# A change to a kernel

A Trainium2 kernel in Tile. Each change is traced through the code before it is run; then its result is given, and at the end why.

## The inputs

From the reference program:

~~~python
D_MODEL = 1024
BATCH = 1
SEQ = 1024
DEPTH = 1
DEC_BATCH = 1
DEC_SEQ = 2048
PAST_LEN = 128
GRID_W = 64
NA_HEADS = 8
NA_HEAD_DIM = 64
NA_WIDTH = NA_HEADS * NA_HEAD_DIM
WIN_R = 8
WIN_C = 16
Q_BLOCK_C = 16
K_BLOCK_C = 32
DN_HEADS = 4
DN_HEAD_DIM = 128
DN_WIDTH = DN_HEADS * DN_HEAD_DIM
CONV_K = 5
CHUNK = 64
N_DIR = 2
EPS = 1e-6
PROJ_SIZES = (3 * NA_WIDTH, NA_WIDTH, 3 * DN_WIDTH, DN_WIDTH, N_DIR * DN_HEADS, N_DIR * DN_HEADS, D_MODEL, D_MODEL)
D_IN = 3 * NA_WIDTH + NA_WIDTH + 3 * DN_WIDTH + DN_WIDTH + 2 * N_DIR * DN_HEADS + 2 * D_MODEL
kernel_name = "hybrid_natten_gdn_encoder"
_drawn_inputs = setup_inputs
def setup_inputs(seed: int = 0) -> dict:
    key = jax.random.key(seed)
    ks = jax.random.split(key, 14)
    nrm = jax.random.normal
    x_prompt = nrm(ks[0], (BATCH, SEQ, D_MODEL), jnp.float32)
    x_sample = nrm(ks[1], (DEC_BATCH, DEC_SEQ, D_MODEL), jnp.float32)
    norm_g = 1.0 + 0.02 * nrm(ks[2], (DEPTH, D_MODEL), jnp.float32)
    w_in = nrm(ks[3], (DEPTH, D_MODEL, D_IN), jnp.float32) * D_MODEL ** -0.5
    attn_q_norm_g = 1.0 + 0.02 * nrm(ks[4], (DEPTH, NA_HEAD_DIM), jnp.float32)
    attn_k_norm_g = 1.0 + 0.02 * nrm(ks[5], (DEPTH, NA_HEAD_DIM), jnp.float32)
    attn_rpb = 0.02 * nrm(ks[6], (DEPTH, NA_HEADS, 2 * WIN_R - 1, 2 * WIN_C - 1), jnp.float32)
    dn_conv_w = nrm(ks[7], (DEPTH, CONV_K, 3 * DN_WIDTH), jnp.float32) * CONV_K ** -0.5
    dn_a_log = jnp.log(jax.random.uniform(ks[8], (DEPTH, N_DIR, DN_HEADS), jnp.float32, minval=1.0, maxval=16.0))
    dt = jnp.exp(jax.random.uniform(ks[9], (DEPTH, N_DIR, DN_HEADS), jnp.float32,
                                    minval=math.log(1e-3), maxval=math.log(1e-1)))
    dn_dt_bias = dt + jnp.log(-jnp.expm1(-dt))
    dn_norm_g = 1.0 + 0.02 * nrm(ks[10], (DEPTH, DN_HEAD_DIM), jnp.float32)
    w_branch_a = nrm(ks[11], (DEPTH, NA_WIDTH, D_MODEL), jnp.float32) * NA_WIDTH ** -0.5
    w_branch_b = nrm(ks[12], (DEPTH, DN_WIDTH, D_MODEL), jnp.float32) * DN_WIDTH ** -0.5
    w_out = nrm(ks[13], (DEPTH, D_MODEL, D_MODEL), jnp.float32) * D_MODEL ** -0.5
    return {"x_prompt": x_prompt, "x_sample": x_sample, "norm_g": norm_g, "w_in": w_in,
            "attn_q_norm_g": attn_q_norm_g, "attn_k_norm_g": attn_k_norm_g, "attn_rpb": attn_rpb,
            "dn_conv_w": dn_conv_w, "dn_a_log": dn_a_log, "dn_dt_bias": dn_dt_bias, "dn_norm_g": dn_norm_g,
            "w_branch_a": w_branch_a, "w_branch_b": w_branch_b, "w_out": w_out}
def setup_inputs(seed=0):
    import zlib
    import numpy as np
    out = dict(_drawn_inputs(seed))
    spreads = {}
    factors = {'norm_g': 5.43,
     'attn_q_norm_g': 8.0,
     'attn_k_norm_g': 8.0,
     'attn_rpb': 112.337,
     'dn_norm_g': 23.926}
    for name, (base, spread) in spreads.items():
        noise = np.random.default_rng([zlib.crc32(name.encode()), seed]).standard_normal(out[name].shape)
        drawn = base * np.exp(spread * noise) if base else spread * noise
        out[name] = __import__('jax').numpy.asarray(drawn.astype(out[name].dtype))
    for name, factor in factors.items():
        out[name] = (out[name] * factor).astype(out[name].dtype)
    return out
~~~

## The kernel

This version passes the check below. Parts that the changes do not touch are left out, as marked.

~~~python
from contextlib import ExitStack
import numpy as np
import concourse.bass as bass
import concourse.tile as tile
from concourse import bass_isa, mybir
F32 = mybir.dt.float32
F16 = mybir.dt.float16
BF16 = mybir.dt.bfloat16
I32 = mybir.dt.int32
AF = mybir.ActivationFunctionType
ALU = mybir.AluOpType
AX = mybir.AxisListType
PSUM = bass.MemoryType.PSUM
DRAM = bass.MemoryType.DRAM
MUL, ADD, SUB, MAX, MIN = ALU.mult, ALU.add, ALU.subtract, ALU.max, ALU.min
D = 1024
EPS = 1e-6
NEG = -1e30
SEQS = (("s", 2048), ("p", 1024))
BLK = 512
NB = 6
QA, KA, VA, ZA, QB, KB, VB, ZB, BA, GA, GB = 0, 512, 1024, 1536, 2048, 2560, 3072, 3584, 4096, 4112, 5136
def constants():
    i = np.arange(128)
    c = np.zeros((128, 768), np.float32)
    c[:, 0:128] = np.eye(128)
    c[:, 128:256] = np.where(i[:, None] <= i[None, :], 0.0, NEG)
    c[:, 256:384] = np.where(i[:, None] >= i[None, :], 0.0, NEG)
    c[:, 384:512] = i[:, None] <= i[None, :]
    c[:, 512:640] = i[:, None] >= i[None, :]
    c[:, 640:768] = 1.0
    return c
class K:
    pass
def emit(nc, tc, x_prompt, x_sample, norm_g, w_in, attn_q_norm_g, attn_k_norm_g, attn_rpb, dn_conv_w, dn_a_log,
         dn_dt_bias, dn_norm_g, w_branch_a, w_branch_b, w_out, cst, y_prompt, y_sample):
    class Pinned:
        def __init__(self, eng, on=False):
            self.eng, self.on, self.last, self.cost = eng, on, None, 0.0
        def pin(self, on):
            self.on, self.last = on, None
        def __getattr__(self, name):
            f = getattr(self.eng, name)
            def call(*a, **k):
# ... lines 45 to 50 left out
                if self.on:
                    if self.last is not None:
                        tc.add_manual_dep(i.ins, self.last.ins.name,
# ... lines 54 to 58 left out
    V, S, G, T, SY = (Pinned(e) for e in (nc.vector, nc.scalar, nc.gpsimd, nc.tensor, nc.sync))
    win = w_in[0]
    def pool(name, bufs=1, side=None, space=None):
        kw = {}
        if space is not None:
            kw["space"] = space
        if side is not None:
            kw["side"] = side
        p = tc.tile_pool(name=name, bufs=bufs, **kw)
        return p, p.__enter__()
    def close(p):
        p.__exit__(None, None, None)
    p_dr, dr = pool("dr", space=DRAM)
    p_cp, cp = pool("cp")
    ident = cp.tile([128, 128], F32, name="ident")
    SY.dma_start(ident, cst[:, 0:128])
    pg = cp.tile([128, 1], F32, name="pg")
    def pow2(m, p, s, k, V=V):
        V.tensor_scalar_max(m, m, 1e-30)
        V.tensor_scalar(p.bitcast(I32), m.bitcast(I32), 0x7F800000, None, op0=ALU.bitwise_and)
        V.tensor_scalar(s.bitcast(I32), p.bitcast(I32), -1.0, float((254 + k) << 23), op0=MUL, op1=ADD)
    def rpow(out, in_, halves, n):
        G.tensor_tensor(out, in_, halves[:, 0:1].to_broadcast([128, n]), op=ALU.pow)
    mhalf = cp.tile([128, 1], F32, name="mhalf")
    G.memset(mhalf, -0.5)
    def allmax(sm, m2, m, ps):
        n = m.shape[1]
        for a in range(0, n, ps[2]):
            c = min(ps[2], n - a)
            pm = ps[0].tile([128, ps[2], 128], F32, name="pm", tag=ps[1])
            for i in range(c):
                T.transpose(pm[:, i], m[:, a + i:a + i + 1].to_broadcast([128, 128]), ident)
            V.tensor_reduce(m2[:, a:a + c], pm[:, 0:c], axis=AX.X, op=MAX)
    def amax(m, t):
        V.tensor_reduce(m, t.rearrange("p k c -> p (k c)"), axis=AX.X, op=MAX, apply_absolute_value=True)
    def whl(hi, lo, st, s):
        S.activation(hi, st, AF.Identity, scale=s)
        V.scalar_tensor_tensor(lo, in0=st, scalar=s, in1=hi, op0=MUL, op1=SUB)
    def gemm(ps, whi, wlo, hh, hl, kt=8, c0=0, c1=128, t0=0, t1=512):
        for k in range(kt):
            T.matmul(ps, whi[:, k, c0:c1], hh[:, k, t0:t1], start=(k == 0), stop=False)
            T.matmul(ps, whi[:, k, c0:c1], hl[:, k, t0:t1], start=False, stop=False)
            T.matmul(ps, wlo[:, k, c0:c1], hh[:, k, t0:t1], start=False, stop=(k == kt - 1))
    HB = BLK // 2
    hdr = [dr.tile([128, 2, 2, 8, HB], F16, name=f"hdr{b}") for b in range(NB)]
    obd = [dr.tile([512, BLK], F32, name=f"obd{b}") for b in range(NB)]
    zad = [dr.tile([512, BLK], F32, name=f"zad{b}") for b in range(NB)]
    szd = [dr.tile([512, BLK], F32, name=f"szd{b}") for b in range(NB)]
    gtd = [dr.tile([16, 128, HB], F32, name=f"gtd{i}") for i in range(2 * NB)]
# ... lines 108 to 110 left out
    def opn(*a, **k):
        q, t = pool(*a, **k)
        stk.append(q)
        return t
    abp = cp.tile([128, 8], F32, name="abp")
    pab, po_, sab, so_ = (abp[:, i:i + 1] for i in range(4))
    wt0 = dr.tile([128, 6 * 1024], F16, name="wt0")
    ud = dr.tile([48, 120, 32], F32, name="ud")
    gg, pq, npq = (cp.tile([128, 1], F32, name=n) for n in ("gg", "pq", "npq"))
    zf = cp.tile([128, 8], F32, name="zf")
    def deltanet():
        SLOTS, UNITS, FIRST, LAST = 7, 34.0, (0, 4), (3, 5)
# ... lines 123 to 128 left out
        ps_sc = opn("ps_sc", bufs=3, space=PSUM)
        ps_lv = opn("ps_lv", bufs=1, space=PSUM)
        ps_mm = opn("ps_mm", bufs=2, space=PSUM)
        hp = opn("hp", bufs=2, side="right")
        TR = (ps_tr, "tr", 4)
        sn = 0
        later, ends_ = {}, []
        gens = {c: [] for c in "SOIFHW"}
        def at(n, f, *a):
            later.setdefault(sn + n, []).append((f, a))
        def end(f, *a):
            ends_.append((f, a))
        def go(c, g):
            gens[c].append([sn, g])
        def advance(cs):
            for c in cs:
                for x in list(gens[c]):
                    if x[0] <= sn:
                        r = next(x[1], "end")
                        if r == "end":
                            gens[c].remove(x)
                        else:
                            x[0] = sn + (r or 1)
        def fill(u):
            while T.cost < u:
                if not next(filler, 0):
                    return
        def step_slot():
            nonlocal sn
            T.cost = 0.0
            for f, a in later.pop(sn, ()):
                f(*a)
            launch()
# ... lines 162 to 167 left out
            advance("FHW")
            for f, a in ends_:
                f(*a)
            ends_.clear()
            fill(UNITS)
            sn += 1
        class Tile:
            def __init__(self, kind, i, c, h=0):
                self.kind, self.i, self.c, self.h, self.left, self.w, self.w_, self.half = kind, i, c, h, 12, None, None, 0
        GT = [(GA, GB)[i % 2] + 128 * (i // 2) for i in range(16)]
        gtile = iter([Tile("g", i, c) for i, c in enumerate(GT)])
        OFF = (0, 0, 0, 0, 3, 5, 7, 9)
# ... lines 180 to 182 left out
        for s in streams[:4]:
            s.append(next(gtile))
        tiles = [t for p in range(5) for s in streams for t in s[p:p + 1]]
        NT = len(tiles)
        for n, t in enumerate(tiles):
            t.n = n
        wsc, wfc = (dcp.tile([128, NT + 5], F32, name=n) for n in ("wsc", "wfc"))
        wm2 = dcp.tile([128, NT + 20, 2], F32, name="wm2")
        WD = 1
        c1 = dcp.tile([128, 8], F32, name="c1")
        gs, fba, dng, gm, dngz = c1[:, 0:1], c1[:, 1:2], c1[:, 2:3], c1[:, 3:4], c1[:, 4:8]
        grow = slot.tile([128, D], F32, name="grow", tag="KQ")
        SY.dma_start(grow, norm_g.to_broadcast([128, D]))
        V.tensor_reduce(gm, grow, axis=AX.X, op=MAX, apply_absolute_value=True)
        pow2(gm, pg, gs, 0)
        V.tensor_scalar(grow, grow, gs, 512.0, op0=MUL, op1=MUL)
        mask = dcp.tile([128, 2, 128], BF16, name="mask")
        mask_ = slot.tile([128, 256], F32, name="mask_", tag="IT")
        ones = dcp.tile([128, 8], F32, name="ones")
        Q64 = dcp.tile([128, 4, 64], F32, name="Q64")
        G.memset(ones, 1.0)
        G.memset(wm2, 0.0)
        G.memset(Q64, 0.0)
        cw = dcp.tile([128, 60], F32, name="cw")
        nal = dcp.tile([128, 8], F32, name="nal")
        dtb = dcp.tile([128, 8], F32, name="dtb")
        def small():
            cwr = wk.tile([60, 128], F32, name="cwr", tag="gr", bufs=1)
# ... lines 211 to 216 left out
            cw_ps = ps_tr.tile([128, 512], F32, name="cw_ps", tag="tr")
# ... lines 218 to 222 left out
        def normalised(src):
            xt = slot.tile([128, D], F32, name="xt", tag="IT")
            SY.dma_start(xt, src)
            yield 2
            jk = slot.tile([128, D], BF16, name="jk", tag="Vt")
            ss = sm.tile([128, 2], F32, name="ss")
# ... lines 229 to 236 left out
        def transposed(xt, hh, hl, t0):
            for half in range(2):
                pt = ps_sc.tile([128, 4, 128], F32, name="pt", tag="sc")
                for j in range(4):
                    k = 4 * half + j
                    T.transpose(pt[:, j, :], xt[:, 128 * k:128 * k + 128], ident)
                ks = slice(4 * half, 4 * half + 4)
                S.activation(hh[:, ks, t0:t0 + 128], pt, AF.Copy)
                V.tensor_tensor(hl[:, ks, t0:t0 + 128], pt, hh[:, ks, t0:t0 + 128], op=SUB)
        def half_tiles():
            return tuple(hp.tile([128, 8, HB], F16, name=n) for n in ("hh", "hl"))
        ahead = []
        def rows():
            def group(g):
                xt = yield from normalised(blk_src[g // 4][128 * (g % 4):128 * (g % 4) + 128, :])
                ahead.append((g, xt))
            for g in range(2, 24):
                while len(gens["H"]) + len(ahead) > min(4, 6 - len(live)):
                    yield
                go("H", group(g))
                yield
# ... lines 258 to 272 left out
        def cols(c, n=128):
            return win[:, c:c + n].rearrange("(k p) c -> p k c", p=128)
        def factors(a, b, ts):
            n = b - a
            m3 = sm.tile([128, 3, 8], F32, name="wma", bufs=1)
# ... lines 278 to 288 left out
        def two(t, st):
            t.w = wdp.tile([128, 2, 8, 128], F16, name="w")
            whl(t.w[:, 0], t.w[:, 1], st, wsc[:, t.n:t.n + 1])
        def staged(src, k):
            n = src.shape[0] // 256
            st = wk.tile([128, n, src.shape[1]], F32, name="wst", tag="xt", bufs=2)
            SY.dma_start(st, src[128 * n * k:128 * n * k + 128 * n].rearrange("(k p) c -> p k c", p=128))
            return st
        def maximum(src, n, k):
            st = staged(src, k)
            yield WD
            amax(wm2[:, n, k:k + 1], st)
            yield
        def split_tile(t, old, k):
            st = staged(win[:, t.c:t.c + 128], k)
            yield WD
            while old is not None and old.left:
                yield
            if t.w_ is None:
                t.w_ = wdp.tile([128, 2, 8, 128], F16, name="w")
# ... lines 309 to 316 left out
        wba = [dcp.tile([128, 8, 16], F16, name=f"wba{i}") for i in range(2)]
        def first_weights(part, tag):
            sts = []
            for t in part:
                st = slot.tile([128, 8, 128], F32, name="wst", tag=tag)
                SY.dma_start(st, cols(t.c))
                amax(wm2[:, t.n, 0:1], st)
                sts.append(st)
            return sts
        def beta_weights():
            sb = wk.tile([128, 8, 16], F32, name="sb", tag="raw1")
            SY.dma_start(sb, cols(BA, 16))
            amax(wm2[:, NT, 0:1], sb)
            factors(NT, NT + 1, ())
            V.tensor_scalar_mul(fba, wfc[:, NT:NT + 1], 2.0)
            whl(wba[0], wba[1], sb, wsc[:, NT:NT + 1])
        def bias_table():
            gq2, gk2 = sm.tile([128, 1], F32, name="gq2", bufs=1), sm.tile([128, 1], F32, name="gk2", bufs=1)
# ... lines 335 to 337 left out
            rp = wk.tile([120, 64], F32, name="rp", tag="gr", bufs=1)
# ... lines 339 to 362 left out
        def weights(k):
            def max_(*a):
                yield from maximum(*a, k)
                maxed[k] += 1
# ... lines 367 to 397 left out
            m1 = sm.tile([128, 2], F32, name="am1", bufs=1)
            V.tensor_reduce(m1[:, 0:1], wm2[:, NT + 1:NT + 9], axis=AX.XY, op=MAX)
            V.tensor_reduce(m1[:, 1:2], wm2[:, NT + 9:NT + 17], axis=AX.XY, op=MAX)
            m3 = sm.tile([128, 3], F32, name="am4", bufs=1)
            V.tensor_reduce(m3, wm2[:, NT + 17:NT + 20], axis=AX.X, op=MAX)
            yield
            m2 = sm.tile([128, 2], F32, name="am2", bufs=1)
# ... lines 405 to 407 left out
            m2 = sm.tile([128, 3], F32, name="am3", bufs=1)
            allmax(sm, m2, m3, TR)
            s3 = sm.tile([128, 3], F32, name="as3", bufs=1)
            pow2(m2, abp[:, 4:7], s3, 14)
            for j, c in enumerate((QA, KA, VA)):
                while streams[4 + j][3].left:
                    yield
                wt = wdp.tile([128, 2, 8, 128], F16, name="w")
# ... lines 416 to 424 left out
        ba = dcp.tile([128, 8, 16], F32, name="ba")
        def halfbank():
            if not banks:
                t = ps_mm.tile([128, 2, HB], F32, name="pp", tag="mm")
                banks.extend((t[:, 1], t[:, 0]))
            return banks.pop()
        def full(*f):
            zs.append(f)
            if not banks:
                for f in zs:
                    f[0](*f[1:])
                zs.clear()
# ... lines 437 to 451 left out
        def evacuate(t, n, pp):
            b, j = divmod(n, 2)
            f = wfc[:, t.n:t.n + 1]
            if t.kind == "r":
                if j == 0:
                    raws[t.h, b, t.i] = wk.tile([128, BLK + 4], F32, name=f"raw{t.i}")
# ... lines 458 to 460 left out
            th = wk.tile([128, HB], F32, name="thz", bufs=3)
# ... lines 462 to 465 left out
            def z():
                V.scalar_tensor_tensor(th, in0=th, scalar=1.0, in1=pp, op0=ADD, op1=MUL)
                at(1, SY.dma_start, (szd, zad)[t.i][b][128 * t.h:128 * t.h + 128, HB * j:HB * j + HB], th)
# ... lines 469 to 477 left out
            def read():
                c = 4 * (n // 2 % 2) + 2 * (n % 2)
                S.activation(ba[:, c:c + 2, :], pb, AF.Identity, scale=fba)
                if n % 4 == 3:
                    go("F", tables(n // 4))
# ... lines 483 to 499 left out
                    def ok(t):
                        if t.w is None:
                            return False
                        q = 6 * t.h + b - 2
                        return t.kind != "r" or j or q < 0 or q in convdone
# ... lines 505 to 526 left out
        def tables(u):
            be, al = ba[:, :, 0:8], ba[:, :, 8:16]
            def tl(name, bufs=3):
                return wk.tile([128, 8, 8], F32, name=name, bufs=bufs)
# ... lines 531 to 534 left out
            tmp = slot.tile([128, 8, 128], F32, name="tmp", tag="IT")
# ... lines 536 to 557 left out
            pc = ps_tr.tile([128, 2, 8, 8], F32, name="pc", tag="tr")
            T.matmul(pc[:, 0, :, 0:4], tri[:, 0, :], q[:, :, 0:4], start=True, stop=True)
            T.matmul(pc[:, 0, :, 4:8], tri[:, 1, :], q[:, :, 4:8], start=True, stop=True)
            T.matmul(pc[:, 1, :, :], tri[:, 2, :], q, start=True, stop=True)
            gc, ngc = tmp[:, 6, 0:64].rearrange("p (a b) -> p a b", a=8), tl("ngc")
            V.tensor_copy(gc, pc[:, 0])
# ... lines 564 to 570 left out
            pr = ps_tr.tile([128, 128], F32, name="pr", tag="tr")
            T.transpose(pr[:64, :], gc.rearrange("p a b -> p (a b)"), ident)
            gr = wk.tile([64, 128], F32, name="gr", tag="gr", bufs=1)
# ... lines 574 to 577 left out
            gd = dr.tile([8, 8, 128], F32, name=f"gd{u}")
# ... lines 579 to 584 left out
            def __init__(self, raw, g, acc, tap, dst):
                self.raw, self.g, self.acc, self.tap, self.dst = raw, g, acc, tap, dst
            def rv(self, t):
                return self.raw[:, t:t + BLK].rearrange("p (c t) -> p c t", c=4)
            def w(self, t):
                return cw[:, 12 * t + self.g:12 * t + self.g + 1]
            def start(self):
                S.activation(self.acc, self.rv(0), AF.Identity, scale=self.w(0))
                S.activation(self.tap, self.rv(1), AF.Identity, scale=self.w(1))
                G.tensor_tensor(self.acc, self.acc, self.tap, op=ADD)
            def more(self, t):
                V.scalar_tensor_tensor(self.acc, in0=self.rv(t), scalar=self.w(t), in1=self.acc, op0=MUL, op1=ADD)
            def silu(self):
                th = self.rv(0)
                S.activation(th, self.acc, AF.Tanh, scale=0.5)
                end(V.scalar_tensor_tensor, self.dst, th, 1.0, self.acc, ADD, MUL)
        def operands(h, b):
            o = K()
            o.KQ = slot.tile([128, 4, 2, 128], F32, name="KQ")
            o.kh = slot.tile([128, 4, 128], F32, name="kh")
            o.V = slot.tile([128, 4, 128], F32, name="Vt")
            o.P = slot.tile([128, 2, 4, 128], F32, name="P")
            o.IT = slot.tile([128, 2, 4, 128], F32, name="IT")
            o.rq = slot.tile([128, 4], F32, name="rq", bufs=8)
# ... lines 609 to 619 left out
            def decays():
# ... lines 621 to 628 left out
                for c in range(4):
# ... lines 630 to 632 left out
                    if c < 3:
                        yield
                dec.append(1)
            go("O", decays())
            ck.start()
# ... lines 638 to 650 left out
            ptk = ps_tr.tile([128, 4, 128], F32, name="ptk", tag="tr")
            for c in range(4):
                T.transpose(ptk[:, c, :], sk[:, c, :], ident)
            nk = wk.tile([128, 4], F32, name="rqk", bufs=4)
# ... lines 655 to 658 left out
            def rsq(r, x):
                V.tensor_scalar_add(r, x, 4 * EPS)
                rpow(r, r, mhalf, 4)
# ... lines 662 to 671 left out
            pt = ps_tr.tile([128, 4, 128], F32, name="ptk2", tag="tr")
            for c in range(4):
                T.transpose(pt[:, c, :], o.kh[:, c, :], ident)
            S.activation(o.KQ[:, :, 0, :], pt, AF.Copy)
            cv.more(4)
            S.activation(flat(rqt), qv, AF.Square)
            yield
            pn = ps_tr.tile([128, 4, 8], F32, name="pn", tag="tr")
            for c in range(4):
                T.matmul(pn[:, c, :], flat(rqt)[:, c, :], ones, start=True, stop=True)
            nq = wk.tile([128, 4], F32, name="rqk", bufs=4)
            rsq(nq, pn[:, :, 0])
# ... lines 684 to 687 left out
            pt = ps_tr.tile([128, 4, 128], F32, name="ptv", tag="tr")
            for c in range(4):
                T.transpose(pt[:, c, :], sv[:, c, :], ident)
            S.activation(o.V, pt, AF.Copy, scale=0.5)
            opstage[0] = 1
            yield
            while not dec:
                yield
            for c2 in range(2):
                gq = ps_tr.tile([128, 2, 2, 128], F32, name="gq", tag="tr")
                for j in range(2):
                    c = 2 * c2 + j
                    T.matmul(gq[:, j].rearrange("p a b -> p (a b)"), o.KQ[:, c, 0, :],
                             o.KQ[:, c].rearrange("p a b -> p (a b)"), start=True, stop=True)
                for j in range(2):
                    c = 2 * c2 + j
# ... lines 704 to 710 left out
            if bi == 0:
                eds[h, b // 2] = dr.tile([2, 8, 4, 32, 32], F32, name=f"ed{h}{b // 2}")
# ... lines 713 to 718 left out
        invdone, invbusy = {}, [False]
        def mm32(out, lhsT, rhs, r, c):
            T.matmul(out, lhsT, rhs, start=True, stop=True, tile_position=(32 * r, 32 * c))
        def inverse(h, it):
            ob = [obs[h, 2 * it], obs[h, 2 * it + 1]]
            ed = eds[h, it]
            rd = dr.tile([2, 8, 4, 32, 32], F32, name=f"rd{h}{it}")
            X = wk.tile([128, 1056], F32, name="X", bufs=1)
            U = wk.tile([128, 1024], F32, name="YT", bufs=1)
            W = wk.tile([128, 704], F32, name="Yo", bufs=1)
# ... lines 729 to 733 left out
            yield 2
            S.activation(Xr[32:64], Ur[32:64].rearrange("p r k -> p k r"), AF.Copy)
            V.tensor_copy(Xr[96:128], Ur[96:128].rearrange("p r k -> p k r"))
            yield
            V.memset(X[:, 0:1024:33], 1.0)
            GD = U[:, 0:256].rearrange("p (b c i) -> p b c i", b=4, c=8)
            A16 = U[:, 256:512].rearrange("p (c i) -> p c i", c=16)
            tmp = U[:, 512:1024]
            Y = W[:, 0:512].rearrange("p (c i) -> p c i", c=16)
# ... lines 743 to 750 left out
            def mulsum(out, x, y, n):
                t = tmp[:, 0:n[0] * n[1] * n[2]].rearrange("p (a b c) -> p a b c", a=n[0], b=n[1])
                V.tensor_tensor(t, x, y, op=MUL)
                V.tensor_reduce(out, t, axis=AX.X, op=ADD)
# ... lines 755 to 759 left out
            for h2 in range(2):
                S.activation(A16[:, 8 * h2:8 * h2 + 8, 8 * h2:8 * h2 + 8], GD[:, h2], AF.Copy)
                for q in range(2):
                    ps, cs = slice(64 * q, 64 * q + 64), slice(8 + 4 * h2, 12 + 4 * h2)
                    S.activation(Y[ps, cs, 16 + 8 * h2:24 + 8 * h2], GD[ps, 2 + h2, q::2, :], AF.Copy)
            for h2 in (1, 0):
                mulsum(T8, Xr[:, None, 16 * h2:16 * h2 + 8, 16 * h2 + 8:16 * h2 + 16].to_broadcast([128, 8, 8, 8]),
# ... lines 767 to 770 left out
                if h2:
                    for q in range(2):
                        ps = slice(64 * q, 64 * q + 64)
                        S.activation(Y[ps, 12:16, 16:24], O8[ps, q::2, :], AF.Copy)
            for q in range(2):
                ps = slice(64 * q, 64 * q + 64)
                S.activation(Y[ps, 0:8, 0:16], A16[ps, q::2, :], AF.Copy)
            for n, (c0, nc_, nk) in enumerate(((0, 4, 8), (4, 2, 16), (6, 2, 16))):
                mulsum(T1[:, c0:c0 + nc_, :], Xr[:, None, 0:16, 16:16 + nk].to_broadcast([128, nc_, 16, nk]),
# ... lines 780 to 794 left out
            RR = wk.tile([128, 2, 512], F32, name="RR", tag="X", bufs=1)
# ... lines 796 to 798 left out
            V.transpose(RR[:, 1], RR[:, 0])
            sl = lambda b: slice(32 * b, 32 * b + 32)
            parts = []
            for order in ((0, 0), (1, 1)), ((0, 1), (1, 0)):
                l = []
                for bi, d in order:
                    u = K()
                    u.d, u.E = d, ob[bi].P[:, d]
                    u.Pd, u.Qd = ((Rt, Rc)[x][:, d, 4 * bi:4 * bi + 4, :] for x in (d, 1 - d))
                    u.pairs = ((0, 1), (2, 3)) if d == 0 else ((1, 0), (3, 2))
                    u.qa, u.qb = u.pairs[0] if d == 0 else u.pairs[1]
                    u.A = 0 if d == 0 else 64
                    u.B = 64 - u.A
                    l.append(u)
                parts.append(l)
            for l in parts:
                for u in l:
                    for b in range(4):
                        if b % 2:
                            S.activation(u.E[sl(b), :, sl(b)], u.Pd[sl(b)], AF.Copy)
                        else:
                            V.tensor_copy(u.E[sl(b), :, sl(b)], u.Pd[sl(b)])
            yield
            for l in parts:
                Z = wk.tile([128, 4, 32], F32, name="Z", bufs=1)
                Z2 = wk.tile([128, 4, 64], F32, name="Z2", bufs=1)
                lv = ps_lv.tile([128, 4, 4, 32], F32, name="lv", tag="lv")
                for u in l:
                    for (a, b) in u.pairs:
                        for c in range(4):
                            mm32(lv[sl(b), 0, c, :], u.E[sl(a), c, sl(b)], u.Qd[sl(a), c, :], a, b)
                    for (a, b) in u.pairs:
                        S.activation(Z[sl(b)], lv[sl(b), 0], AF.Copy)
                yield
                for u in l:
                    for (a, b) in u.pairs:
                        for c in range(4):
                            mm32(lv[sl(a), 1, c, :], Z[sl(b), c, :], u.Pd[sl(b), c, :], b, a)
                    for c in range(4):
                        mm32(lv[sl(u.qb), 2, c, :], u.Pd[sl(u.qb), c, :], Z[sl(u.qb), c, :], u.qb, u.qb)
                    ca, cb = 32 * u.qa - u.A, 32 * u.qb - u.A
                    V.tensor_copy(Q64[sl(u.qa), :, ca:ca + 32], u.Qd[sl(u.qa)])
                    S.activation(Q64[sl(u.qb), :, cb:cb + 32], u.Qd[sl(u.qb)], AF.Copy)
                    for (a, b) in u.pairs:
                        S.activation(u.E[sl(a), :, sl(b)], lv[sl(a), 1], AF.Copy)
                    V.tensor_copy(Q64[sl(u.qb), :, ca:ca + 32], lv[sl(u.qb), 2])
                yield
                lv = ps_lv.tile([128, 2, 4, 64], F32, name="lv2", tag="lv")
                for u in l:
                    A, B = u.A, u.B
                    for c in range(4):
                        T.matmul(lv[B:B + 64, 0, c, :], u.E[A:A + 64, c, B:B + 64], Q64[A:A + 64, c, :], start=True, stop=True)
                    V.tensor_copy(Z2[B:B + 64], lv[B:B + 64, 0])
                yield
                for u in l:
                    A, B = u.A, u.B
                    for c in range(4):
                        T.matmul(lv[A:A + 64, 1, c, :], Z2[B:B + 64, c, :], u.E[B:B + 64, c, B:B + 64], start=True, stop=True)
                    S.activation(u.E[A:A + 64, :, B:B + 64], lv[A:A + 64, 1], AF.Copy)
                yield
            invdone[h, it] = True
            invbusy[0] = False
        visits, live, chains = {}, set(), [0]
        SS = {}
        def chain(h, prompt, d):
# ... lines 864 to 868 left out
            for n, (b, c) in enumerate(cs):
# ... lines 870 to 874 left out
                P, IT = o.P[:, d], o.IT[:, d]
# ... lines 876 to 878 left out
                M = o.P[:, o.d0, c, :]
                pk = ps_sc.tile([128, 4, 128], F32, name="pk", tag="sc")
                t = wk.tile([128, 128], F32, name="t", bufs=3)
                if not first_chunk:
                    S0 = SS[key]
                    T.matmul(pk[:, 0], o.KQ[:, c, 0, :], S0, start=True, stop=True)
                    T.matmul(pk[:, 1], o.KQ[:, c, 1, :], S0, start=True, stop=True)
                    V.scalar_tensor_tensor(t, in0=pk[:, 0], scalar=col(tb.egc), in1=o.V[:, c, :], op0=MUL, op1=SUB)
                else:
                    S.activation(t, o.V[:, c, :], AF.Copy, scale=-1.0)
                yield
                T.matmul(pk[:, 0], P[:, c, :], t, start=True, stop=True)
                if not last_chunk:
                    vn2 = wk.tile([128, 128], F32, name="vn2", bufs=3)
                    S.activation(vn2, pk[:, 0], AF.Identity, scale=col(tb.nbeg))
                vn = wk.tile([128, 128], F32, name="vn", bufs=3)
# ... lines 895 to 901 left out
                if not last_chunk:
                    T.matmul(pk[:, 2], o.kh[:, c, :], vn2, start=True, stop=True)
                T.matmul(pk[:, 3], IT[:, c, :], vn, start=True, stop=True)
                if first_chunk:
                    SS[key] = wk.tile([128, 128], F32, name=f"S{int(prompt)}{d}", bufs=1)
# ... lines 907 to 909 left out
                if first_chunk and first_visit:
                    S.activation(M, pk[:, 3], AF.Copy)
                else:
                    V.tensor_tensor(M, M, pk[:, 3], op=ADD)
# ... lines 914 to 918 left out
        def finish(o):
            M = o.P[:, o.d0]
            ss = sm.tile([128, 4], F32, name="ssf", bufs=2)
# ... lines 922 to 925 left out
            a = sm.tile([128, 4], F32, name="af", bufs=4)
# ... lines 927 to 935 left out
            pt = ps_tr.tile([128, 4, 128], F32, name="ptf", tag="tr")
# ... lines 937 to 947 left out
        def launch():
# ... lines 949 to 962 left out
            if l and not invbusy[0] and opdone.get((l[0][0], 2 * l[0][1] + 1), sn) < sn:
                invbusy[0] = True
                go("I", inverse(*l.pop(0)))
            l = todo["sc"]
            if n_bias and len(rel) > 24:
                go("W", bias_table())
                n_bias.clear()
            if l and chains[0] < 3 and (l[0][0], 2 if l[0][1] else l[0][2]) in invdone:
                chains[0] += 1
# ... lines 972 to 974 left out
        with tc.high_priority(1000):
            for i in range(2):
                g = normalised(blk_src[0][128 * i:128 * i + 128, :])
                try:
                    while True:
                        next(g)
                except StopIteration as e:
# ... lines 982 to 993 left out
        for e in (T, V, S, G, SY):
            e.pin(True)
        go("W", rows_h())
        go("W", rows())
        go("W", weights(0))
        go("W", weights(1))
        while 59 not in rel or any(todo.values()) or any(gens.values()) or later:
            step_slot()
        for e in (T, V, S, G, SY):
# ... lines 1003 to 1006 left out
    oad = [dr.tile([512, BLK], F32, name=f"oad{b}") for b in range(NB)]
    TB = 256
    PIN, LA, LB, LC, LQ, SBB, PHB, SQB, QSB, OTB = 7, 5, 2, 1, 2, 2, 2, 5, 2, 1
    PW = [5, 4, 3]
    BTB = 3
    XB = 3
    XS = [12, 20, 28]
# ... lines 1014 to 1019 left out
    NPS = [2, 1, 2, 2]
# ... lines 1021 to 1025 left out
    def bias_tile(h, rt):
        nr = 16 if rt == 1 else 12
        bt = wk.tile([128, 3, nr * 32], F32, name="bt", tag="bt", bufs=BTB)
# ... lines 1029 to 1043 left out
    def pair(hp_):
        w = K()
        w.hp, w.rt, w.q, w.k, w.sq = hp_, None, {}, {}, []
        w.hi, w.lo = (nw.tile([128, 3, 8, 128], F16, name=f"w{n}", tag=f"w{n}") for n in ("hi", "lo"))
        w.vd = dr.tile([48, 64, 256], F16, name=f"vd{hp_}")
        w.p = [None] * 3
        return w
    def pair_scales(w, V):
        fs = []
        for j in range(3):
            fs.append(sm.tile([128, 1], F32, name=f"fn{j}", bufs=2))
            V.tensor_scalar(fs[j], w.p[j], pg, 2.0 ** -23, op0=MUL, op1=MUL)
        w.frow = sm.tile([128, 2, 4], F32, name="frow", bufs=2)
        for j in range(4):
            V.tensor_copy(w.frow[:, 1, j:j + 1], fs[j // 2])
        V.scalar_tensor_tensor(w.frow[:, 0, :], in0=w.frow[:, 1, :], scalar=1.0 / 64, in1=w.frow[:, 1, :], op0=MUL, op1=MUL)
        w.fo = sm.tile([128, 1], F32, name="fo", bufs=3)
        V.tensor_scalar(w.fo, fs[2], zf[:, 4 + w.hp:5 + w.hp], 2.0 ** 20, op0=MUL, op1=MUL)
    def load_weights(n, src, hi, lo, done, s=None):
        def load():
            st = wk.tile([128, src.shape[0] // 128, src.shape[1]], F32, name="wst", tag="xt", bufs=XB)
            with tc.issue_after(anchors["last"].ins):
                SY.dma_start(st, src.rearrange("(k p) c -> p k c", p=128))
            if s is None:
                at(2, "dve", biggest, st)
            else:
                at(3, "act", high, st, s)
        def biggest(st):
            m = sm.tile([128, 1], F32, name="wm")
            VP.tensor_reduce(m, st.rearrange("p k c -> p (k c)"), axis=AX.X, op=MAX, apply_absolute_value=True)
            at(2, "pe", spread, st, m)
        def spread(st, m):
            pm = ps_Q.tile([128, 128], F32, name="pm", tag="Q")
            TP.transpose(pm, m.to_broadcast([128, 128]), ident)
            at(1, "dve", scale, st, pm)
        def scale(st, pm):
            m2 = sm.tile([128, 1], F32, name="wm2")
            VP.tensor_reduce(m2, pm, axis=AX.X, op=MAX)
            ps = sm.tile([128, 2], F32, name="wps", bufs=8)
            pow2(m2, ps[:, 0:1], ps[:, 1:2], 14, VP)
            done(ps[:, 0:1])
            at(1, "act", high, st, ps[:, 1:2])
        def high(st, s):
            SP.activation(hi, st, AF.Identity, scale=s)
            at(1, "dve", low, st, s)
        def low(st, s):
            VP.scalar_tensor_tensor(lo, in0=st, scalar=s, in1=hi, op0=MUL, op1=SUB)
        at(n, "dma", load)
    def next_pair(w):
        def done(j):
            def f(p):
                w.p[j] = p
                if j == 2:
                    pair_scales(w, VP)
            return f
        for j, c in enumerate((QA, KA, VA)):
            load_weights(XS[j], win[:, c + 128 * w.hp:c + 128 * w.hp + 128], w.hi[:, j], w.lo[:, j], done(j))
    TP, VP, SP = Pinned(T, PIN & 1), Pinned(V, PIN & 2), Pinned(S, PIN & 4)
    def proj_mm(w, b, t):
        hh, hl = H[b]
        ts = slice(128 * t, 128 * t + 128)
        pp = ps_mm.tile([128, 384], F32, name="ppn", tag="mm")
        for k in range(8):
            TP.matmul(pp, hh[:, k, ts], w.hi[:, :, k, :], start=(k == 0), stop=False)
            yield
            TP.matmul(pp, hh[:, k, ts], w.lo[:, :, k, :], start=False, stop=False)
            yield
            TP.matmul(pp, hl[:, k, ts], w.hi[:, :, k, :], start=False, stop=(k == 7))
            yield
        at(0, "act", proj_parts, w, b, t, pp)
    def proj_parts(w, b, t, pp):
        qs = wk.tile([128, 384], F32, name="qs", bufs=QSB)
        SP.activation(qs, pp, AF.Copy)
        sq = wk.tile([128, 4, 64], F32, name="sqn", bufs=SQB)
        SP.activation(sq.rearrange("p a b -> p (a b)"), qs[:, 0:256], AF.Square)
        vt = wk.tile([128, 2, 128], F16, name="vt")
        SP.activation(vt[:, 0], qs[:, 256:384], AF.Copy, scale=2.0 ** -20)
        def norm():
            ss = sm.tile([128, 4], F32, name="ssn")
            VP.tensor_reduce(ss, sq, axis=AX.X, op=ADD)
            G.tensor_tensor(ss, ss, w.frow[:, 0, :], op=MUL)
            G.tensor_scalar(ss, ss, 1.0, EPS, op0=MUL, op1=ADD)
            rpow(ss, ss, mhalf, 4)
            G.tensor_tensor(ss, ss, w.frow[:, 1, :], op=MUL)
            VP.scalar_tensor_tensor(vt[:, 1], in0=qs[:, 256:384], scalar=2.0 ** -20, in1=vt[:, 0], op0=MUL, op1=SUB)
            r0 = row0[b] + 2 * t
            anchors[b] = anchors["last"] = SY.dma_start(w.vd[r0:r0 + 2].rearrange("r c e -> (r c) e"), vt.rearrange("p a b -> p (a b)"))
            at(1, "dve", scale, ss)
        def scale(ss):
            VP.tensor_tensor(sq, qs[:, 0:256].rearrange("p (a b) -> p a b", a=4),
                             ss[:, :, None].to_broadcast([128, 4, 64]), op=MUL)
            w.sq.append(sq.rearrange("p a b -> p (a b)"))
            if t % 2:
                at(1, "pe", proj_tr, w, b, t // 2)
        at(1, "dve", norm)
    def proj_tr(w, b, t2):
        pt = ps_Q.tile([128, 2, 256], F32, name="pqk", tag="Q")
# ... lines 1141 to 1144 left out
        if t2 == 0:
            w.q[b] = tuple(nk.tile([128, BLK], F16, name=n, bufs=5) for n in ("qh", "ql"))
        sq = 0 if b < 4 else 1
        if sq not in w.k:
            w.k[sq] = tuple(nk.tile([128, (2048, 1024)[sq]], F16, name=f"{n}{sq}", bufs=(1, 2)[sq]) for n in ("kh", "kl"))
# ... lines 1150 to 1154 left out
        def high():
            SP.activation(qv(qh), pq_, AF.Identity, scale=gg)
            SP.activation(kh[:, bs], pt[:, 1], AF.Copy)
        def low():
            VP.scalar_tensor_tensor(qv(ql), in0=pq_, scalar=gg, in1=qv(qh), op0=MUL, op1=SUB)
            VP.tensor_tensor(kl[:, bs], pt[:, 1], kh[:, bs], op=SUB)
            nonlocal done
            done += 1
        at(1, "act", high)
        at(1, "dve", low)
    def unit_scores(u):
        w, b, cb, hd = u.w, u.b, u.cb, u.hd
# ... lines 1167 to 1170 left out
        if (cb, hd) == (0, 0):
            if w.rt != rt:
                w.rt, w.bts = rt, [None, None]
            w.Os = wk.tile([128, 4, 128], F32, name="Os")
# ... lines 1175 to 1180 left out
        pS = ps_S.tile([128, 512], F32, name="pS", tag="S")
# ... lines 1182 to 1184 left out
        u.Sb = wk.tile([128, 512], F32, name="Sb", bufs=SBB)
        mx = sm.tile([128, 1], F32, name="mx")
        VP.tensor_tensor_reduce(out=u.Sb[:, 0:N], in0=pS[:, 0:N], in1=w.bts[hd][:, (0, 1, 1, 2)[cb], :], scale=1.0,
                                scalar=-3e38, op0=ADD, op1=MAX, accum_out=mx)
        u.nm = sm.tile([128, 1], F32, name="nm")
        VP.tensor_tensor(u.nm, mx, npq, op=MUL)
    def unit_exp(u):
        N = 32 * u.nr
        u.sme = sm.tile([128, 1], F32, name="sme", bufs=8)
        SP.activation(u.Sb[:, 0:N], u.Sb[:, 0:N], AF.Exp, scale=pq, bias=u.nm, accum_out=u.sme)
    def unit_transpose(u):
        w, N = u.w, 32 * u.nr
        if u.hd == 0:
            w.vw = wk.tile([128, 4, 256], F16, name="vw")
# ... lines 1199 to 1201 left out
        pT = ps_T.tile([128, 512], F32, name="pT", tag="T")
        for j in range(u.nr // 4):
            TP.transpose(pT[:, 128 * j:128 * j + 128], u.Sb[:, 128 * j:128 * j + 128], ident)
        u.ph = wk.tile([128, 512], F16, name="ph", bufs=PHB)
        u.pl = wk.tile([128, 512], F16, name="pl", bufs=PHB)
        SP.activation(u.ph[:, 0:N], pT[:, 0:N], AF.Copy)
        u.pT = pT
    def unit_low(u):
        N = 32 * u.nr
        VP.tensor_tensor(u.pl[:, 0:N], u.pT[:, 0:N], u.ph[:, 0:N], op=SUB)
        u.rs = sm.tile([128, 1], F32, name="rsn")
        VP.reciprocal(u.rs, u.sme)
    def unit_values(u):
        po = ps_O.tile([128, 2, 64], F32, name="pon", tag="o")
        nch = u.nr // 4
        for j in range(nch):
            js = slice(128 * j, 128 * j + 128)
            vv = u.vw[:, j, :].rearrange("p (a h e) -> p a h e", a=2, h=2)[:, :, u.hd, :]
            TP.matmul(po, u.ph[:, js], vv, start=(j == 0), stop=False)
            TP.matmul(po[:, 0], u.pl[:, js], vv[:, 0], start=False, stop=(j == nch - 1))
        u.po = po
    def unit_out(u):
        po, hs = u.po, slice(64 * u.hd, 64 * u.hd + 64)
        SP.activation(u.Os[:, u.cb, hs], po[:, 1], AF.Identity, scale=u.rs)
        VP.scalar_tensor_tensor(u.Os[:, u.cb, hs], in0=po[:, 0], scalar=u.rs, in1=u.Os[:, u.cb, hs], op0=MUL, op1=ADD)
    def block_out(u):
        pO = ps_T.tile([128, BLK], F32, name="pO", tag="T")
        for cb in range(4):
            TP.transpose(pO.rearrange("p (r c) -> p r c", c=64)[:, :, 16 * cb:16 * cb + 16], u.Os[:, cb], ident)
        dst = lambda d: d[u.b][128 * u.w.hp:128 * u.w.hp + 128, :]
        ot = wk.tile([128, BLK], F32, name="otn", bufs=OTB)
        SY.dma_start(ot, dst(zad))
        def gate():
            VP.scalar_tensor_tensor(ot, in0=pO, scalar=u.w.fo, in1=ot, op0=MUL, op1=MUL)
            SY.dma_start(dst(oad), ot)
        at(1, "dve", gate)
    def split(src, s, hi, lo, bufs):
        kt = src.shape[0] // 128
        st = wk.tile([128, kt, src.shape[1]], F32, name="wst", tag="xt", bufs=bufs)
        SY.dma_start(st, src.rearrange("(k p) c -> p k c", p=128))
        whl(hi, lo, st, s)
    def branch_weights(n):
        for e in range(8):
            if e % 2 == 0:
                y = h1.tile([128, 2, 2, 2, 4, 128], F16, name=f"y{e}", tag="h", bufs=4)
                for i in range(2):
                    for j in range(2):
                        wy[e + i, j] = y[:, i, j, 0], y[:, i, j, 1]
            for j in range(2):
                load_weights(n + 3 * e + j, (w_branch_a, w_branch_b)[j][0][:, 128 * e:128 * e + 128], *wy[e, j], None, sab)
    wy = {}
    H = [None] * NB
    for b in (4, 5, 0, 1, 2, 3):
        H[b] = [(h1 if b > 3 else hr).tile([128, 8, BLK], F16, name=f"r{n}{b}", tag="h", bufs=4 if b > 3 else 8)
                for n in "hl"]
    def load_H(b):
        for j in range(2):
            for i in range(2):
                SY.dma_start(H[b][i][:, :, HB * j:HB * j + HB], hdr[b][:, i, j])
# ... lines 1261 to 1267 left out
    def early():
        nonlocal ps_g, p_g
        for p in (p_Q, p_mm):
            close(p)
        p_g, ps_g = pool("p_g", bufs=3, side="right", space=PSUM)
    ps_g = p_g = None
    units, B, C, E, O, sn, done = [], [], [], [], [], 0, 0
    later = {}
    def at(n, eng, f, *a):
        later.setdefault((sn + n, eng), []).append((f, a))
    def run(eng):
        for f, a in later.pop((sn, eng), ()):
            f(*a)
    def work(n, mm):
        for _ in range(n):
            next(mm, None)
# ... lines 1284 to 1345 left out
    def big(name, *shape):
        return hr.tile([128, *shape], F32 if len(shape) == 3 else F16, name=name, tag="h", bufs=8)
    def chunk(i, pool, **kw):
# ... lines 1349 to 1359 left out
        m = sm.tile([128, 1], F32, name="om")
        V.tensor_reduce(m, x.rearrange("p a k t -> p (a k t)"), axis=AX.X, op=MAX, apply_absolute_value=True)
        m2 = sm.tile([128, 1], F32, name="om2")
        allmax(sm, m2, m, (ps_g, "g", 1))
        c.pp, s = sm.tile([128, 1], F32, name="opp"), sm.tile([128, 1], F32, name="osp")
        pow2(m2, c.pp, s, 14)
        op = pool.tile([128, 2, 2, 4, TB], F16, name="op", **kw)
# ... lines 1367 to 1369 left out
        m_ = pool.tile([128, 2, 8, TB], F16, name="mm", **kw)
        c.mh, c.ml = m_[:, 0], m_[:, 1]
        return c
    def merged(c):
        for e in range(8):
            us = []
            for j in range(2):
                th = c.th[j].rearrange("p a k t -> p (a k) t")[:, e]
                y = ps_g.tile([128, TB], F32, name="py_", tag="g")
                gemm(y, wy[e, j][0], wy[e, j][1], c.o[j][0], c.o[j][1], kt=4, t1=TB)
                V.scalar_tensor_tensor(th, in0=th, scalar=1.0, in1=y, op0=ADD, op1=MUL)
                us.append(th)
            G.tensor_tensor(us[0], us[0], us[1], op=ADD)
            S.activation(c.mh[:, e, :], us[0], AF.Copy, scale=2.0 ** -26)
            V.scalar_tensor_tensor(c.ml[:, e, :], in0=us[0], scalar=2.0 ** -26, in1=c.mh[:, e, :], op0=MUL, op1=SUB)
# ... lines 1385 to 1392 left out
    XB = 4
    woh = pw.tile([128, 8, D], F16, name="woh")
    wol = pw.tile([128, 8, D], F16, name="wol")
# ... lines 1396 to 1398 left out
    fab = pw.tile([128, 1], F32, name="fab")
    V.tensor_tensor(fab, pab, po_, op=MUL)
    V.tensor_scalar_mul(fab, fab, 2.0 ** (-1 + 26 - 42))
    for n, i in enumerate(order):
# ... lines 1403 to 1408 left out
        fo = sm.tile([128, 1], F32, name="ofo")
        V.tensor_tensor(fo, c.pp, fab, op=MUL)
        for t in range(TB // 128):
            ts = slice(128 * t, 128 * t + 128)
            xt = wk.tile([128, D], F32, name="xo", tag="xt", bufs=XB)
            SY.dma_start(xt, xs[t0 + 128 * t:t0 + 128 * t + 128, :])
            for n2 in range(2):
                ns = slice(512 * n2, 512 * n2 + 512)
                po = ps_o.tile([128, 512], F32, name="po_", tag="o")
# ... lines 1418 to 1429 left out
_INS = ["x_prompt", "x_sample", "norm_g", "w_in", "attn_q_norm_g", "attn_k_norm_g", "attn_rpb", "dn_conv_w", "dn_a_log",
        "dn_dt_bias", "dn_norm_g", "w_branch_a", "w_branch_b", "w_out"]
_OUTS = [("y_prompt", (1, 1024, 1024)), ("y_sample", (1, 2048, 1024))]
def kernel(**inputs):
# ... lines 1434 to 1438 left out
    aps = {n[3:]: nc.dram_tensor(n, a.shape, mybir.dt.from_np(a.dtype), kind="ExternalInput").ap()
           for n, a in arrays.items()}
    for n, shape in _OUTS:
        aps[n] = nc.dram_tensor(f"out_{n}", shape, F32, kind="ExternalOutput").ap()
# ... lines 1443 to 1447 left out
~~~

## The check

Each version is built for the chip and then run in the instruction-level simulator with its race detector on. The run must end, and the outputs must be finite and agree with the reference within bounds. A version can fail by a data race, a semaphore race, a deadlock, NaN or inf, wrong values, a read of memory that it has not written, or a refusal by the build. The simulator fills memory that was never written with NaN and refuses most reads of bytes that still belong to an earlier tile. Tile gives a tile its slot at its first write; tiles of one tag take their slots in the order in which the code first writes them, while other ready work may be reordered; a deadlock over slots is found when the kernel is built. The race detector takes semaphore waits and drains, with what follows from them, as order. Queue order serves between TensorE's matmuls and transposes, except in the row-tile case below; on another engine it does not order a compute instruction's write after an earlier compute instruction's read, whatever the distance. It also counts as data races, when nothing orders them, two engines on one PSUM bank and 32-partition quadrant, reads included; two matmuls from different row tiles of one tiling mode into one bank and quadrant; and two Pool instructions in which different Q7 cores both read or both write the same 16 partitions, the cores being counted from each operand's start partition. A wait on an engine's compute instruction covers its earlier compute instructions. Most reads of SBUF or PSUM bytes last written under another tensor's name are refused, padding included.

## Change 1, to the kernel above

~~~diff
--- before.py
+++ after.py
@@ -827,6 +827,7 @@
                     for (a, b) in u.pairs:
                         for c in range(4):
                             mm32(lv[sl(b), 0, c, :], u.E[sl(a), c, sl(b)], u.Qd[sl(a), c, :], a, b)
+                for u in l:
                     for (a, b) in u.pairs:
                         S.activation(Z[sl(b)], lv[sl(b), 0], AF.Copy)
                 yield
@@ -836,6 +837,7 @@
                             mm32(lv[sl(a), 1, c, :], Z[sl(b), c, :], u.Pd[sl(b), c, :], b, a)
                     for c in range(4):
                         mm32(lv[sl(u.qb), 2, c, :], u.Pd[sl(u.qb), c, :], Z[sl(u.qb), c, :], u.qb, u.qb)
+                for u in l:
                     ca, cb = 32 * u.qa - u.A, 32 * u.qb - u.A
                     V.tensor_copy(Q64[sl(u.qa), :, ca:ca + 32], u.Qd[sl(u.qa)])
                     S.activation(Q64[sl(u.qb), :, cb:cb + 32], u.Qd[sl(u.qb)], AF.Copy)
@@ -848,12 +850,15 @@
                     A, B = u.A, u.B
                     for c in range(4):
                         T.matmul(lv[B:B + 64, 0, c, :], u.E[A:A + 64, c, B:B + 64], Q64[A:A + 64, c, :], start=True, stop=True)
-                    V.tensor_copy(Z2[B:B + 64], lv[B:B + 64, 0])
+                for u in l:
+                    V.tensor_copy(Z2[u.B:u.B + 64], lv[u.B:u.B + 64, 0])
                 yield
                 for u in l:
                     A, B = u.A, u.B
                     for c in range(4):
                         T.matmul(lv[A:A + 64, 1, c, :], Z2[B:B + 64, c, :], u.E[B:B + 64, c, B:B + 64], start=True, stop=True)
+                for u in l:
+                    A, B = u.A, u.B
                     S.activation(u.E[A:A + 64, :, B:B + 64], lv[A:A + 64, 1], AF.Copy)
                 yield
             invdone[h, it] = True
~~~

### Trace

1. The diff, all inside `inverse`.
- Hunk 1 splits the first loop: all `mm32(lv[sl(b), 0, c, :], …)` for both `u`, then all copies into `Z[sl(b)]`.
- Hunk 2 splits the second loop: all `mm32` into `lv[., 1]` and `lv[., 2]` for both `u`, then the copies into `Q64` and `u.E`.
- Hunk 3 splits the matmuls into `lv2[B:B+64, 0]` from the copies into `Z2`.
- Hunk 4 splits the matmuls into `lv2[A:A+64, 1]` from the copies into `u.E`.
- No tile, tag, shape or engine changes. Pool `ps_lv`, `bufs=1`, tag "lv".

2. Banks. `lv` is `[128, 4, 4, 32]` F32: 512 elements, 2048 bytes, one bank. `lv2` is `[128, 2, 4, 64]`: also 512 elements, one bank. All writes of a stage share that bank and differ only by quadrant and column.

3. Indices. Each part `l` holds one `u` with d=0 and one with d=1. Part 1 runs d=0 then d=1, part 2 runs d=1 then d=0.
- d=0: pairs (0,1),(2,3); qa=0, qb=1; A=0, B=64.
- d=1: pairs (1,0),(3,2); `u.pairs[1]` gives qa=3, qb=2; A=64, B=0.
- `mm32(…, r, c)` sets `tile_position=(32*r, 32*c)`, so r is the row tile and c the output quadrant.

4. Hunk 1. Do two row tiles write one quadrant? d=0 writes quadrant 1 from row 0 and quadrant 3 from row 2. d=1 writes quadrant 0 from row 1 and quadrant 2 from row 3. Each quadrant has a single row tile. The `Z` slices of the two `u` are disjoint (1,3 against 0,2), and the matmuls read only `E` and `Qd`, so deferring the copies changes no value.

5. Hunk 2, values. The d=0 matmuls read `Z[1]`, `Z[3]`, `Pd`; the d=1 matmuls read `Z[0]`, `Z[2]`, `Pd`. None reads `Q64` or `E`, which the deferred copies write. The PSUM regions are distinct: slot 1 takes quadrants 0,2 (d=0) and 1,3 (d=1); slot 2 takes quadrant 1 (d=0) and 2 (d=1). Every matmul has `start=True, stop=True`. The Trainium skill, PSUM — Partial Sum Buffer, states that such a matmul clears bits and leaves data, so results awaiting a copy survive.

6. Hunk 2, row tiles, part 1, in issue order.
- d=0: row 1 into quadrant 0; row 3 into quadrant 2; then `mm32(lv[sl(u.qb), 2, …], …, u.qb, u.qb)`, row 1 into quadrant 1.
- d=1: pair (1,0) has b=0, a=1, so row 0 into quadrant 1; pair (3,2), row 2 into quadrant 3; qb=2, row 2 into quadrant 2.
- Quadrant 1 is written from row 1 (d=0, slot 2) and by the very next matmul from row 0 (d=1, slot 1).
- Quadrant 2 is written from row 3 (d=0, slot 1) and later from row 2 (d=1, slot 2).
All four use 32×32 tiles, one tiling mode.

7. What ordered these before? Between the two `u` stood `S.activation(u.E[sl(a), :, sl(b)], lv[sl(a), 1], AF.Copy)` and `V.tensor_copy(Q64[sl(u.qb), …], lv[sl(u.qb), 2])`. Those reads wait on the d=0 matmuls through semaphores. The d=1 write into quadrant 1 had to wait on the VectorE read of quadrant 1, and the write into quadrant 2 on the ScalarE read of quadrant 2. That chain ordered the row tiles transitively.

8. Does any other wait still close it? The d=1 matmuls need `Z[0]` and `Z[2]`, written by ScalarE in hunk 1's stage. Those copies wait only on hunk 1's matmuls, all issued before the d=0 matmuls of this stage. `Pd` comes from `RR`, written earlier. A `yield` stands before and after the stage, not between the two `u`, so no other instruction is traced between them. Tile gives two TensorE instructions on one tile queue order only. The check refuses queue order across row tiles, and the same PSUM page states that different row tiles may not access one bank at once and that software must synchronise them. The pair in quadrant 1 is left unordered.

9. Part 2, the last trip. d=1 writes quadrant 1 from row 0, quadrant 3 from row 2, quadrant 2 from row 2. d=0 follows with quadrant 0 from row 1, quadrant 2 from row 3, quadrant 1 from row 1. Quadrants 2 and 1 again see two row tiles with no reader between.

10. Across stages: row 0 into quadrant 1 (hunk 1) and row 1 into quadrant 1 (hunk 2) are separated by the `Z[sl(1)]` copy, which the later matmul reads.

11. Hunk 3. d=0 writes partitions 64–127 from rows 0–63; d=1 writes 0–63 from rows 64–127. Quadrants are disjoint, as are the `Z2` halves. `u.B` equals the old `B`.

12. Hunk 4. d=0 writes partitions 0–63 from rows 64–127 and needs `Z2[64:128]`, whose copy waited on the hunk 3 matmuls. d=1 is the mirror case. `A, B` are rebound in the copy loop. Each `u.E` is a different `P[:, d]` slice, so the deferred write meets no foreign reader.

13. Parts of `inverse` and `Pinned.call` are left out; the printed edge is an ordering edge on one queue.

14. Weighing. Hunks 1, 3 and 4 close, and the values stay the same. Hunk 2 removes the only semaphore chain between matmuls from different row tiles into quadrants 1 and 2 of the `lv` bank, on every call of `inverse`. The forecast is a data race, met in the first `inverse`, part 1, second stage.

Verdict before the run: it fails with a data race (chance of passing: 10 in 100).

### Result

The version failed with a data race.

~~~text
PsumBankConflict: PSUM bank conflict (core 0): PE WRITE(lv_3606) and the earlier PE WRITE(lv_3606) both use PSUM bank 5, partitions 32-63, and nothing orders them: the earlier instruction is PE instruction #3980 and engine PE is only synchronized with PE instructions through #3928. PSUM collision: two Tensor Engine matmuls from different row tiles (stationary operands at SBUF partitions 32 and 0, tiling mode 32x32) write the same PSUM bank quadrant (partitions 32-63 and 32-63) without ordering. The PE array runs different row tiles of one tiling mode concurrently; on trn2 this is NRT error 1004 (PSUM_COLLISION) at 4 or more fp32 columns per matmul and silently wrong sums at 1-2 columns.
Prior Instruction I-3673 :  PE Matmult out=[dt.float32@lv_3606_set+16736:[[512, 32], [1, 32]]] in=[dt.float32@Z_3604_set+4192:[[128, 32], [1, 32]], dt.float32@RR_3424_set+33376:[[1024, 32], [1, 32]]] start_tensor_calc=True stop_tensor_calc=True tile_size=(32, 32) tile_position=(32, 32) 
Current Instruction I-3674 :  PE Matmult out=[dt.float32@lv_3606_set+16512:[[512, 32], [1, 32]]] in=[dt.float32@RR_3424_set+384:[[1024, 32], [1, 32]], dt.float32@Z_3604_set:[[128, 32], [1, 32]]] start_tensor_calc=True stop_tensor_calc=True tile_size=(32, 32) tile_position=(0, 32) 
~~~

## Trying a fix

Steps 6 to 8 found it: I-3673, PE #3980, is slot 2, c=3 (offset 16736, tile (32, 32)); I-3674 is slot 1, c=0 (16512, tile (0, 32)). PE is synchronized only through #3928. A reader must stand between the slots; both units can stay grouped.

~~~diff
--- before.py
+++ after.py
@@ -836,4 +836,8 @@
                         for c in range(4):
                             mm32(lv[sl(a), 1, c, :], Z[sl(b), c, :], u.Pd[sl(b), c, :], b, a)
+                for u in l:
+                    for (a, b) in u.pairs:
+                        S.activation(u.E[sl(a), :, sl(b)], lv[sl(a), 1], AF.Copy)
+                for u in l:
                     for c in range(4):
                         mm32(lv[sl(u.qb), 2, c, :], u.Pd[sl(u.qb), c, :], Z[sl(u.qb), c, :], u.qb, u.qb)
@@ -842,6 +846,4 @@
                     V.tensor_copy(Q64[sl(u.qa), :, ca:ca + 32], u.Qd[sl(u.qa)])
                     S.activation(Q64[sl(u.qb), :, cb:cb + 32], u.Qd[sl(u.qb)], AF.Copy)
-                    for (a, b) in u.pairs:
-                        S.activation(u.E[sl(a), :, sl(b)], lv[sl(a), 1], AF.Copy)
                     V.tensor_copy(Q64[sl(u.qb), :, ca:ca + 32], lv[sl(u.qb), 2])
                 yield
~~~

Slot 1 alone gives each quadrant one row tile: 1, 0, 3, 2 for quadrants 0 to 3. Slot 2 writes quadrants 1 and 2 only after ScalarE has read them into `u.E`, and those reads wait on the slot 1 matmuls. The slot 2 operands are `Pd` and `Z`, so moving the `E` copies changes no value. No tile or count is added. The remaining risk is a shifted engine order meeting a left-out line. Chance of passing: 91 in 100.

The patched version passed the check.

The pass confirms that a ScalarE read between slots 1 and 2 orders the row tiles; the patched version was not run on a chip. It cures the fault and keeps both units grouped, but gives up issuing the slot 2 matmuls directly behind slot 1. "A reader must stand between the slots" was too strong: a reader between the units also served before the change, and with the units grouped a drain between the slots would order the row tiles too. The loop covers both parts, and no other printed place needs mending.

## Why change 1 failed

The rule is in the message and in the Trainium skill, PSUM — Partial Sum Buffer: matmuls from different row tiles of one tiling mode may not write one bank and quadrant at once, and software must synchronise them. Before the change, the copies out of `lv` stood between the two units: each waited on the first unit's matmuls, and the second unit's writes into quadrants 1 and 2 waited on them.

A chip would be harmed if the writes overlap: these write 32 fp32 columns, and the page reports error 1004 at 4 or more.

The trace in hindsight. Steps 6 to 8 hold and decided it: step 6 listed the pair that was reported, step 7 the lost reads, and step 8 the lack of any other wait. The message confirms part 1, second stage. Step 8's claim that nothing is traced between the two `u`, and step 13's ordering edge, rested partly on left-out lines of `Pinned.call`; the message settles that TensorE had no such synchronisation.

The further pairs, quadrant 2 in step 6 and part 2 in step 9, were not reported, since the check stopped at the first conflict. The patched version orders them too, because ScalarE reads slot 1 of quadrants 1 and 2 before slot 2 is written in either part. Its pass agrees with steps 4, 11 and 12 on hunks 1, 3 and 4, though no run tested one of these hunks alone.

To carry over. When PSUM evacuation copies are moved behind a batch of tiled matmuls, list the row tile and the output bank and quadrant of every matmul in the batch. Check that any two row tiles of one tiling mode writing the same quadrant of one bank are still ordered by semaphore waits or a drain.
